# A change to a kernel

A Trainium2 kernel in raw Bass. Each change is traced through the code before it is run; then its result is given, and at the end why.

## The inputs

From the reference program:

~~~python
D_MODEL = 1024
BATCH = 1
SEQ = 1024
DEPTH = 2
GRID_W = 64
CTX_LEN = 256
EPS = 1e-6
NEG_INF = -1e30
HEAD_DIM = 64
N_Q_HEADS = (D_MODEL // 2) // HEAD_DIM
N_KV_HEADS = N_Q_HEADS // 4
Q_GROUP = N_Q_HEADS // N_KV_HEADS
WINDOW = 128
BLOCK = 128
ROPE_BASE = 10000.0
ATT_WIDTH = N_Q_HEADS * HEAD_DIM
KV_WIDTH = N_KV_HEADS * HEAD_DIM
GM_WIDTH = D_MODEL // 2
GM_GROUPS = 8
GM_GROUP_DIM = GM_WIDTH // GM_GROUPS
CHUNK = 128
Q_END = ATT_WIDTH
KV_END = Q_END + 2 * KV_WIDTH
IN_WIDTH = KV_END + 2 * GM_WIDTH
MIX_WIDTH = ATT_WIDTH + GM_WIDTH
POOL_SIZES = (2, 4, 8, 16)
POOL_GROUPS = len(POOL_SIZES)
POOL_GROUP_DIM = D_MODEL // POOL_GROUPS
D_FF_DENSE = 256 * ((8 * D_MODEL // 3 + 255) // 256)
N_EXPERTS = 8
TOP_K = 2
D_FF_EXPERT = 7 * D_MODEL // 2
N_EVEN = (DEPTH + 1) // 2
N_ODD = DEPTH // 2
kernel_name = "hybrid_window_gmlp_pool_moe_dit"
_drawn_inputs = setup_inputs
def setup_inputs(seed: int = 0) -> dict:
    key = jax.random.key(seed)
    ks = jax.random.split(key, 24)
    D = D_MODEL
    f32 = jnp.float32
    nrm = lambda k, shp, s: jax.random.normal(k, shp, f32) * s
    return {
        "x": nrm(ks[0], (BATCH, SEQ, D), 1.0),
        "c": nrm(ks[1], (BATCH, D), 1.0),
        "ctx": nrm(ks[2], (BATCH, CTX_LEN, D), 1.0),
        "c_ctx": nrm(ks[3], (D,), 1.0),
        "w_ada": nrm(ks[4], (DEPTH, D, 6 * D), D ** -0.5),
        "b_ada": nrm(ks[5], (DEPTH, 6 * D), 0.02),
        "w_in": nrm(ks[6], (N_EVEN, D, IN_WIDTH), D ** -0.5),
        "attn_sink": nrm(ks[7], (N_EVEN, N_Q_HEADS), 1.0),
        "gm_gain": 1.0 + nrm(ks[8], (N_EVEN, GM_WIDTH), 0.1),
        "gm_w_s": nrm(ks[9], (N_EVEN, GM_GROUPS, CHUNK, CHUNK), CHUNK ** -0.5),
        "gm_b_s": 1.0 + nrm(ks[10], (N_EVEN, GM_GROUPS, CHUNK), 0.1),
        "w_out": nrm(ks[11], (N_EVEN, MIX_WIDTH, D), MIX_WIDTH ** -0.5),
        "ffn_w_gate": nrm(ks[12], (N_EVEN, D, D_FF_DENSE), D ** -0.5),
        "ffn_w_up": nrm(ks[13], (N_EVEN, D, D_FF_DENSE), D ** -0.5),
        "ffn_w_down": nrm(ks[14], (N_EVEN, D_FF_DENSE, D), D_FF_DENSE ** -0.5),
        "pool_w": nrm(ks[15], (N_ODD, POOL_GROUPS, POOL_GROUP_DIM, POOL_GROUP_DIM), POOL_GROUP_DIM ** -0.5),
        "pool_scale": 1.0 + nrm(ks[16], (N_ODD, D), 0.1),
        "router_w": nrm(ks[17], (N_ODD, D, N_EXPERTS), D ** -0.5),
        "moe_w_gate": nrm(ks[18], (N_ODD, N_EXPERTS, D, D_FF_EXPERT), D ** -0.5),
        "moe_w_up": nrm(ks[19], (N_ODD, N_EXPERTS, D, D_FF_EXPERT), D ** -0.5),
        "moe_w_down": nrm(ks[20], (N_ODD, N_EXPERTS, D_FF_EXPERT, D), D_FF_EXPERT ** -0.5),
        "final_gain": 1.0 + nrm(ks[21], (D,), 0.1),
    }
def setup_inputs(seed=0):
    import zlib
    import numpy as np
    out = dict(_drawn_inputs(seed))
    spreads = {}
    factors = {'attn_sink': 31.127}
    for name, (base, spread) in spreads.items():
        noise = np.random.default_rng([zlib.crc32(name.encode()), seed]).standard_normal(out[name].shape)
        drawn = base * np.exp(spread * noise) if base else spread * noise
        out[name] = __import__('jax').numpy.asarray(drawn.astype(out[name].dtype))
    for name, factor in factors.items():
        out[name] = (out[name] * factor).astype(out[name].dtype)
    return out
~~~

## The kernel

This version passes the check below. Parts that the changes do not touch are left out, as marked.

~~~python
from contextlib import ExitStack
import numpy as np
import concourse.bass as bass
from concourse import mybir
P = 128
D = 1024
SEQ = 1024
CTX_LEN = 256
DEPTH = 2
GRID_W = 64
EPS = 1e-6
NEG_INF = -1e30
HEAD = 64
Q_HEADS = D // 2 // HEAD
KV_WIDTH = Q_HEADS // 4 * HEAD
Q_END = Q_HEADS * HEAD
KV_END = Q_END + 2 * KV_WIDTH
GM_GROUPS = 8
WINDOW = 128
POOL_SIZES = (2, 4, 8, 16)
ROPE_BASE = 10000.0
FF_DENSE = 2816
FF_EXPERT = 3584
N_EXPERTS = 8
TOP_K = 2
REST_VECTORS = [(0, v) for v in range(2, 6)] + [(1, v) for v in range(6)]
KD = D // P
TX = SEQ // P
TC = CTX_LEN // P
CHUNK_FF = 256
# ... lines 31 to 38 stand in the diff
LISTED_TILES = SLOT_TILES + TILES_PASS
def constants():
    f = np.float32
    out = {"ident": np.eye(P, dtype=f), "ones": np.ones((P, P), f)}
    axis = HEAD // 2
    inv = (f(ROPE_BASE) ** (-np.arange(0, axis, 2, dtype=f) / f(axis))).astype(f)
    t = np.arange(SEQ)
    angle = np.stack([(t // GRID_W).astype(f)[:, None] * inv, (t % GRID_W).astype(f)[:, None] * inv], 1)
    cos, sin = np.cos(angle).astype(f), np.sin(angle).astype(f)
    out["cos"] = np.stack([cos, cos], 2).reshape(SEQ, HEAD)
    out["sin"] = np.stack([-sin, sin], 2).reshape(SEQ, HEAD)
    q, k = np.arange(P)[:, None], np.arange(-P, 2 * P)[None, :]
    out["mask"] = np.where(abs(k - q) <= WINDOW, 0.0, NEG_INF).astype(f)
    full = np.zeros((len(POOL_SIZES), SEQ, SEQ), f)
    for g, w in enumerate(POOL_SIZES):
        for i in range(SEQ):
            lo, hi = max(i - w // 2, 0), min(i + (w - 1 - w // 2), SEQ - 1) + 1
            full[g, lo:hi, i] = f(1.0) / f(hi - lo)
            full[g, i, i] -= f(1.0)
    tile = [slice(i * P, (i + 1) * P) for i in range(TX)]
    out["band"] = np.stack([full[:, tile[i], tile[i]] for i in (0, 1, TX - 1)], 1)
    out["edge"] = np.stack([full[:, tile[0], tile[1]], full[:, tile[1], tile[0]]], 1)
    out["before"] = np.triu(np.ones((P, P), f), 1)
    out["count_up"] = np.arange(MAX_PASSES_PAD, dtype=f)
    out["width_starts"] = np.array((0,) + WIDTHS[:-1], f)
    out["half_starts"] = (np.arange(TOKENS // ROUND) * 2 * ROUND).astype(f)
# ... lines 65 to 71 left out
    def sem(name):
        used.append(nc.alloc_semaphore(f"{phase}_{name}"))
        return used[-1]
    ctx.callback(clear)
    return sem
def modulation_phase(nc, mod, dram, keep):
    F, R = mybir.dt.float32, mybir.dt.float32r
    ACT, ALU = mybir.ActivationFunctionType, mybir.AluOpType
    ctx = ExitStack()
    with ctx:
        def sb(n, s, d=F):
            return ctx.enter_context(nc.sbuf_tensor(f"mod_{n}", s, d))
# ... lines 84 to 88 left out
        sem = phase_semaphores(nc, ctx, "mod")
# ... lines 90 to 102 left out
        x_full = sb("x_full", [P, 2, TOKENS])
        wide_ps = [ps(f"wide{i}", [P, 512]) for i in range(2)]
        col_ps = [ps(f"col{i}", [P, 4, 2]) for i in range(2)]
        turn_ps = [ps(f"turn{i}", [P, TOKENS]) for i in range(3)]
        small_ld, x_ld = sem("small_ld"), [sem(f"x_ld{i}") for i in range(3)]
# ... lines 108 to 111 left out
        turned, whole, rounded, split = sem("turned"), sem("whole"), sem("rounded"), sem("split")
# ... lines 113 to 128 left out
        def _(pool):
            x_tiles = mod["x"].rearrange("a (t p) d -> p (a t) d", p=P)
            pool.dma_start(x_sb[:, 0:4, :], x_tiles[:, 0:4, :]).then_inc(x_ld[0], 16)
            pool.dma_start(x_sb[:, 4:TX, :], x_tiles[:, 4:TX, :]).then_inc(x_ld[1], 16)
            pool.dma_start(x_sb[:, TX:TX + TC, :], mod["ctx"].rearrange("a (t p) d -> p (a t) d", p=P)).then_inc(x_ld[2], 16)
# ... lines 134 to 173 left out
        def _(act):
            act.wait_ge(small_ld, 48)
            act.activation(c_silu[:, :, :], c_col[:, :, :], ACT.Silu).then_inc(silu, 1)
            for t in range(TX + TC):
                act.wait_ge(x_ld[min(t // 4, 2)], 16)
# ... lines 179 to 184 left out
            for t in range(TX + TC):
                act.activation(x_sb[:, t, :], x_sb[:, t, :], ACT.Copy, scale=rstd[:, t:t + 1]).then_inc(normed, 1)
            act.wait_ge(col_out, CHUNKS)
            i = 0
            for first, tiles, col in GROUPS:
                w = tiles * P
                for k in range(KD):
                    act.wait_ge(turned, i + 1)
                    if i >= 2:
                        act.wait_ge(split, i - 1)
# ... lines 195 to 198 left out
                    act.activation(keep["x_hi"][:, k, first * P:first * P + w], x_full[:, i % 2, 0:w], ACT.Copy)\
                       .then_inc(rounded, 1)
                    i += 1
        @block.vector
        def _(dve):
# ... lines 204 to 231 left out
            for first, tiles, _ in GROUPS:
                for k in range(KD):
                    dve.wait_ge(rounded, i + 1)
                    here = slice(first * P, (first + tiles) * P)
                    dve.tensor_tensor(keep["x_lo"][:, k, here], x_full[:, i % 2, 0:tiles * P],
                                      keep["x_hi"][:, k, here].bitcast(F), ALU.subtract).then_inc(split, 1)
                    i += 1
def projection_phase(nc, w_in, dram, keep):
    F, R = mybir.dt.float32, mybir.dt.float32r
    ACT, ALU = mybir.ActivationFunctionType, mybir.AluOpType
    ctx = ExitStack()
    with ctx:
        def sb(n, s, d=F):
            return ctx.enter_context(nc.sbuf_tensor(f"proj_{n}", s, d))
# ... lines 246 to 250 left out
        sem = phase_semaphores(nc, ctx, "proj")
        W = 256
        raw = [sb(f"raw{i}", [P, KD, W]) for i in range(2)]
        w_hi = [sb(f"w_hi{i}", [P, KD, W], R) for i in range(2)]
        w_lo = [sb(f"w_lo{i}", [P, KD, W], R) for i in range(2)]
# ... lines 256 to 264 left out
        rounded, split, mm, turned, turned_out, ready, chain, squared = (
            sem(n) for n in ("rounded", "split", "mm", "turned", "turned_out", "ready", "chain", "squared"))
# ... lines 267 to 275 left out
        def _(sp):
            rows = w_in.rearrange("a (k p) f -> p (a k) f", p=P)
            for i, piece in enumerate(PIECES):
                if i >= 2:
                    sp.wait_ge(split, i - 1)
                to, done = raw[i % 2], raw_ld[i % 2]
# ... lines 282 to 297 left out
        def _(pe):
# ... lines 299 to 308 left out
            for u, (i, t) in enumerate(UNITS):
                pe.wait_ge(split, i + 1)
# ... lines 311 to 324 left out
        def _(act):
            def round_piece(i):
# ... lines 327 to 329 left out
                act.activation(w_hi[i % 2][:, :, :], raw[i % 2][:, :, :], ACT.Copy).then_inc(rounded, 1)
            def copy_turned(u):
# ... lines 332 to 334 left out
                if piece[0] == "q":
                    to = keep["q_t"][:, 2 * int(piece[1]):2 * int(piece[1]) + 2, t * P:(t + 1) * P]
                    act.activation(to, turn_ps[i % 2][:, :, :], ACT.Copy, scale=float(HEAD) ** -0.5).then_inc(turned_out, 1)
                else:
                    act.activation(keep["k_t"][:, t * P:(t + 1) * P], turn_ps[i % 2][:, 0, :], ACT.Copy).then_inc(turned_out, 1)
# ... lines 340 to 359 left out
        def _(dve):
# ... lines 361 to 365 left out
            def rest(i):
                dve.wait_ge(rounded, i + 1)
                dve.tensor_tensor(w_lo[i % 2][:, :, :], raw[i % 2][:, :, :], w_hi[i % 2][:, :, :].bitcast(F), ALU.subtract)\
                   .then_inc(split, 1)
            def rotate(u, t, heads, to):
# ... lines 371 to 376 left out
                for s in range(2):
# ... lines 378 to 380 left out
                    last = dve.tensor_tensor(o, x, y.to_broadcast([P, heads, 2, HEAD // 4]), ALU.mult)
# ... lines 382 to 410 left out
def attention_phase(nc, sink, w_ada, dram, keep):
    F = mybir.dt.float32
    ACT, ALU, AX = mybir.ActivationFunctionType, mybir.AluOpType, mybir.AxisListType
    ctx = ExitStack()
    with ctx:
        def sb(n, s, d=F):
            return ctx.enter_context(nc.sbuf_tensor(f"att_{n}", s, d))
# ... lines 418 to 422 left out
        sem = phase_semaphores(nc, ctx, "att")
# ... lines 424 to 594 left out
        def _(act):
# ... lines 596 to 608 left out
            def divide(s):
# ... lines 610 to 614 left out
                act.activation(prob[b][:, 0:last - first], prob[b][:, 0:last - first], ACT.Copy, scale=inverse[b][:, :])\
                   .then_inc(scaled, 1)
                act.wait_ge(far_exp, s + 1)
                act.activation(prob[b][:, 3 * P:3 * P + CTX], prob[b][:, 3 * P:3 * P + CTX], ACT.Copy, scale=inverse[b][:, :])\
                   .then_inc(scaled, 1)
            def copy_turned(s):
# ... lines 621 to 626 left out
                act.activation(prob_t[g % 2][:, 0:(last - first) // P, h, :],
                               near_t[:, 0:last - first].rearrange("p (a q) -> p a q", q=P), ACT.Copy).then_inc(near_copied, 1)
                act.wait_ge(far_turned, s + 1)
                act.activation(prob_t[g % 2][:, 3:3 + TC, h, :], far_t[:, 0:CTX].rearrange("p (a q) -> p a q", q=P), ACT.Copy)\
# ... lines 631 to 639 left out
def modulation_rest_phase(nc, b_ada, w_out, dram, keep):
    F = mybir.dt.float32
    ACT, ALU = mybir.ActivationFunctionType, mybir.AluOpType
    ctx = ExitStack()
    with ctx:
        def sb(n, s):
            return ctx.enter_context(nc.sbuf_tensor(f"rest_{n}", s, F))
        sem = phase_semaphores(nc, ctx, "rest")
# ... lines 648 to 657 left out
        KB = 2
        BLOCKS = KD // KB
        raw = [sb(f"raw{i}", [P, KB, D]) for i in range(2)]
        raw_ld, rounded, split = [sem(f"raw_ld{i}") for i in range(2)], sem("rounded"), sem("split")
        block = ctx.enter_context(nc.Block())
        @block.sync
        def _(sp):
# ... lines 665 to 672 left out
            for b in range(BLOCKS):
                if b >= 2:
                    sp.wait_ge(split, b - 1)
                sp.dma_start(raw[b % 2][:, :, :], blocks[:, b * KB:(b + 1) * KB, :]).then_inc(raw_ld[b % 2], 16)
# ... lines 677 to 695 left out
        def _(act):
            for b in range(BLOCKS):
                act.wait_ge(raw_ld[b % 2], 16 * (b // 2 + 1))
                act.activation(keep["w_out_hi"][:, b * KB:(b + 1) * KB, :], raw[b % 2][:, :, :], ACT.Copy).then_inc(rounded, 1)
        @block.vector
        def _(dve):
# ... lines 702 to 709 left out
            for b in range(BLOCKS):
                dve.wait_ge(rounded, b + 1)
                dve.tensor_tensor(keep["w_out_lo"][:, b * KB:(b + 1) * KB, :], raw[b % 2][:, :, :],
                                  keep["w_out_hi"][:, b * KB:(b + 1) * KB, :].bitcast(F), ALU.subtract).then_inc(split, 1)
# ... lines 714 to 719 left out
def mixer_output_phase(nc, gm, dram, keep):
    F, R = mybir.dt.float32, mybir.dt.float32r
    ACT, ALU = mybir.ActivationFunctionType, mybir.AluOpType
    ctx = ExitStack()
    with ctx:
        def sb(n, s, d=F):
            return ctx.enter_context(nc.sbuf_tensor(f"mix_{n}", s, d))
# ... lines 727 to 731 left out
        sem = phase_semaphores(nc, ctx, "mix")
# ... lines 733 to 740 left out
        cat_hi = [sb(f"cat_hi{i}", [P, KD, P], R) for i in range(2)]
        cat_lo = [sb(f"cat_lo{i}", [P, KD, P], R) for i in range(2)]
# ... lines 743 to 751 left out
        ld, x_ld = sem("ld"), [sem(f"x_ld{i}") for i in range(2)]
# ... lines 753 to 765 left out
        def _(sp):
# ... lines 767 to 769 left out
            for t in range(TX):
                if t >= 2:
                    sp.wait_ge(x_ok, t - 1)
                sp.dma_start(x_in[t % 2][:, :], x_tiles[t]).then_inc(x_ld[t % 2], 16)
# ... lines 774 to 821 left out
        def _(act):
            for i in range(2):
                act.wait_ge(w_turned, i + 1)
                act.activation(w_s_t[:, 4 * i:4 * i + 4, :], turn_ps[i][:, :, :], ACT.Copy).then_inc(w_copied, 1)
            act.wait_ge(mean_ok, 1)
            act.activation(root[:, :], mean[:, :], ACT.Sqrt).then_inc(rooted, 1)
            def round_cat(t):
                for half in range(2):
# ... lines 830 to 833 left out
                    act.activation(cat_hi[t % 2][:, 4 * half:4 * half + 4, :], by_feature(t, half), ACT.Copy)\
                       .then_inc(cat_rounded, 1)
            def norm(t):
# ... lines 837 to 845 left out
                act.activation(x_norm[t % 2][:, :], x_new[t % 2][:, :], ACT.Copy, scale=srstd[:, t:t + 1]).then_inc(x_normed, 1)
# ... lines 847 to 852 left out
        def _(dve):
# ... lines 854 to 872 left out
            def rest_cat(t):
                for half in range(2):
                    dve.wait_ge(cat_rounded, 2 * t + half + 1)
                    dve.tensor_tensor(cat_lo[t % 2][:, 4 * half:4 * half + 4, :], by_feature(t, half),
                                      cat_hi[t % 2][:, 4 * half:4 * half + 4, :].bitcast(F), ALU.subtract).then_inc(cat_split, 1)
            def add(t):
# ... lines 879 to 886 left out
                dve.wait_ge(x_ld[t % 2], 16 * (t // 2 + 1))
# ... lines 888 to 906 left out
def pool_phase(nc, pool_w, pool_scale, ident, dram):
    F = mybir.dt.float32
    ACT, ALU = mybir.ActivationFunctionType, mybir.AluOpType
    ctx = ExitStack()
    with ctx:
        def sb(n, s, d=F):
            return ctx.enter_context(nc.sbuf_tensor(f"pool_{n}", s, d))
# ... lines 914 to 918 left out
        sem = phase_semaphores(nc, ctx, "pool")
# ... lines 920 to 1016 left out
        def _(act):
# ... lines 1018 to 1023 left out
            def copy(t):
                for half in range(2):
# ... lines 1026 to 1028 left out
                    act.activation(diff[t % 2][:, half * 512:(half + 1) * 512], diff_ps[half][:, :], ACT.Copy)\
                       .then_inc(copied, 1)
            def copy_turned(t):
                for half in range(2):
# ... lines 1033 to 1035 left out
                    act.activation(diff_t[t % 2][:, 4 * half:4 * half + 4, :], turn_ps[half][:, :, :], ACT.Copy)\
                       .then_inc(turned_out, 1)
            def norm(t):
# ... lines 1039 to 1043 left out
                act.activation(x_norm[t % 2][:, :], x[:, t, :], ACT.Copy, scale=rstd[:, TX + t:TX + t + 1]).then_inc(normed, 1)
# ... lines 1045 to 1091 left out
def routing_phase(nc, router_w, dram, keep):
    F, I = mybir.dt.float32, mybir.dt.int32
    ACT, ALU, AX = mybir.ActivationFunctionType, mybir.AluOpType, mybir.AxisListType
    ctx = ExitStack()
    with ctx:
        def sb(n, s, d=F):
            return ctx.enter_context(nc.sbuf_tensor(f"route_{n}", s, d))
# ... lines 1099 to 1103 left out
        sem = phase_semaphores(nc, ctx, "route")
        E = N_EXPERTS
        router = sb("router", [P, KD, E])
        before = sb("before", [P, P])
        ones = sb("ones", [P, P])
        expert_of = sb("expert_of", [P, E])
# ... lines 1110 to 1112 left out
        h = [sb(f"h{i}", [P, TOKENS]) for i in range(2 * KD)]
# ... lines 1114 to 1133 left out
        count, above, table_f = sb("count", [P, M]), sb("above", [P, M, len(WIDTHS)]), sb("table_f", [P, 2, M])
        width_of = sb("width_of", [P, len(WIDTHS)])
        half_of, halves = sb("half_of", [P, TOKENS // ROUND]), sb("halves", [P, E, TOKENS // ROUND])
        zeros = sb("zeros", [P, LISTED_TILES], I)
        turn_ps = [ps(f"turn{i}", [P, TOKENS]) for i in range(3)]
        logit_t_ps = [ps(f"logit_t{g}", [P, TOKENS]) for g in range(2)]
# ... lines 1140 to 1142 left out
        x_ld = [sem(f"x_ld{g}") for g in range(2)]
# ... lines 1144 to 1149 left out
        def _(sp):
            for g in range(2):
                sp.dma_start(x[:, 4 * g:4 * g + 4, :], dram["xn"][g * TOKENS:(g + 1) * TOKENS, :].rearrange("(t p) d -> p t d", p=P))\
                  .then_inc(x_ld[g], 16)
            for to, name in ((before[:, :], "before"), (ones[:, :], "ones"), (keep["tokens"][:, :], "tokens")):
                sp.dma_start(to, dram[name]).then_inc(ld, 16)
            sp.dma_start(expert_of[:, :], dram["count_up"][0:E].partition_broadcast(P)).then_inc(ld, 16)
# ... lines 1157 to 1167 left out
        def _(pe):
# ... lines 1169 to 1176 left out
            for g in range(2):
                pe.wait_ge(x_ld[g], 16)
# ... lines 1179 to 1207 left out
        def _(dve):
# ... lines 1209 to 1215 left out
            for g in range(2):
                dve.wait_ge(logit_t_mm, g + 1)
                dve.tensor_copy(logits_t[:, g * TOKENS:(g + 1) * TOKENS], logit_t_ps[g][0:E, :]).then_inc(logit_t_out, 1)
# ... lines 1219 to 1228 left out
            for i in range(TOP_K):
                m = dve.tensor_tensor(chosen[i][:, :, :], best_f[:, :, i:i + 1].to_broadcast([P, TX, E]),
                                      over_tiles(expert_of[:, :]), ALU.is_equal)
            link(m)
            dve.tensor_tensor(either[:, :, :], chosen[0][:, :, :], chosen[1][:, :, :], ALU.add).then_inc(either_ok, 1)
            dve.tensor_tensor(gap[:, :], best[:, :, 1], best[:, :, 0], ALU.subtract).then_inc(gap_ok, 1)
# ... lines 1235 to 1246 left out
            dve.tensor_scalar(small["over"][:, :], chose, float(TOKENS), None, ALU.is_gt)
            dve.tensor_tensor(halves[:, :, :], chose.unsqueeze(2).to_broadcast([P, E, TOKENS // ROUND]),
                              half_of[:, :].unsqueeze(1).to_broadcast([P, E, TOKENS // ROUND]), ALU.is_gt)
# ... lines 1250 to 1252 left out
            link(dve.tensor_scalar(small["gap2"][:, :], small["half"][:, :], float(-ROUND), float(TOKENS), ALU.mult, ALU.add))
            link(dve.tensor_tensor(small["gap2"][:, :], small["gap2"][:, :], small["over"][:, :], ALU.mult))
            link(dve.tensor_scalar(small["room"][:, :], small["gap2"][:, :], -1.0, float(TOKENS), ALU.mult, ALU.add))
# ... lines 1256 to 1258 left out
            link(dve.tensor_tensor(starts[:, :], ends[:, :], small["passes"][:, :], ALU.subtract))
# ... lines 1260 to 1262 left out
            link(dve.scalar_tensor_tensor(slots[:, :, :], over_tiles(starts[:, :]), float(TOKENS), ranks[:, :, :],
# ... lines 1264 to 1273 left out
            link(dve.tensor_tensor(part[:, :, :], by_expert(starts[:, :]), by_pass, ALU.subtract))
# ... lines 1275 to 1280 left out
            link(dve.tensor_tensor(part[:, :, :], here[:, :, :], by_expert(expert_of[:, :]), ALU.mult))
            dve.reduce_sum(table_f[:, 0, :], part[:, :, :], AX.X)
            link(dve.tensor_tensor(above[:, :, :], count[:, :].unsqueeze(2).to_broadcast([P, M, len(WIDTHS)]),
                                   width_of[:, :].unsqueeze(1).to_broadcast([P, M, len(WIDTHS)]), ALU.is_gt))
# ... lines 1285 to 1287 left out
def output_phase(nc, final_gain, dram, keep, out):
    F = mybir.dt.float32
    ACT, ALU = mybir.ActivationFunctionType, mybir.AluOpType
    ctx = ExitStack()
    with ctx:
        def sb(n, s, d=F):
            return ctx.enter_context(nc.sbuf_tensor(f"out_{n}", s, d))
        sem = phase_semaphores(nc, ctx, "out")
# ... lines 1296 to 1303 left out
        x_ld = [sem(f"x_ld{t}") for t in range(TX)]
# ... lines 1305 to 1308 left out
        def _(sp):
            sp.dma_start(gain[:, :], final_gain.partition_broadcast(P)).then_inc(ld, 16)
            for t in range(TX):
                sp.dma_start(x[:, t, :], dram["x3"][t * P:(t + 1) * P, :]).then_inc(x_ld[t], 16)
# ... lines 1313 to 1334 left out
        def _(dve):
            def add(t):
                dve.wait_ge(x_ld[t], 16)
# ... lines 1338 to 1344 left out
                dve.wait_ge(squared, t + 1)
                dve.tensor_scalar(mean[:, t:t + 1], sums[:, t:t + 1], 1.0 / D, EPS, ALU.mult, ALU.add).then_inc(mean_ok, 1)
                dve.wait_ge(rooted, t + 1)
                dve.reciprocal(rstd[:, t:t + 1], root[:, t:t + 1]).then_inc(ready, 1)
                dve.wait_ge(ready, t + 1)
                if t >= 2:
                    dve.wait_ge(stored[t % 2], 16 * (t // 2))
                dve.scalar_tensor_tensor(result[t % 2][:, :], x[:, t, :], rstd[:, t:t + 1], gain[:, :], ALU.mult, ALU.mult)\
                   .then_inc(done, 1)
            add(0)
            dve.wait_ge(ld, 16)
            for t in range(TX):
                if t + 1 < TX:
                    add(t + 1)
                norm(t)
def expert_mlp_phase(nc, name, shape, weights, columns, ident, rows_of, y_rows, table, prepare=None):
    F, R = mybir.dt.float32, mybir.dt.float32r
    ACT, ALU, AX = mybir.ActivationFunctionType, mybir.AluOpType, mybir.AxisListType
    passes, C = shape
    gate_w, up_w, down_w = weights
    ctx = ExitStack()
    with ctx:
        def sb(n, s, d=F):
# ... lines 1368 to 1383 stand in the diff
        x_full = h_full
        h = [sb(f"h{i}", [P, FB, 2, TOKENS], R) for i in range(2)]
        y_t = sb("y_t", [P, KD, TOKENS])
        y_out = sb("y_out", [P, 2, D])
        g_ps = [ps(f"g{f}") for f in range(FB)]
# ... lines 1389 to 1396 stand in the diff
        x_turned, x_rounded, x_whole, x_split = (sem(n) for n in ("x_t", "x_rnd", "x_wh", "x_spl"))
        g_done, u_done, silu_done, h_whole, h_rounded, h_split = (sem(n) for n in ("g_mm", "u_mm", "silu", "h_wh", "h_rnd", "h_spl"))
        halves_added, y_whole = sem("halves"), sem("y_wh")
        y_done, y_added, y_turned, y_left, y_right = (sem(n) for n in ("y_mm", "y_add", "y_t2", "y_l", "y_r"))
        W0, U0, X0, H0, Y0, A0, T0, O0 = 1, 2 * FB, KD, FB, 2 * KD, 4, KD, TILES_PASS
        block = ctx.enter_context(nc.Block())
        def each_pass(eng, body):
            if table is None:
                for p in range(passes):
                    body(p)
                return
            with eng.Fori(0, passes) as p:
                width_no = eng.value_load(table[0:1, 1, bass.ds(p, 1)], min_val=0, max_val=len(WIDTHS))
                with eng.If(width_no > 0):
                    body(p)
                    eng.nop()
        def each_width(eng, who, body):
            if table is None:
                for p in range(passes):
                    body(p, TOKENS, False)
                return
            this = bass.OrderedEngineSet([eng.engine])
            counter = nc.alloc_registers(f"{name}_{who}_pass", engines=this)
# ... lines 1420 to 1438 left out
            with nc.body(head, valid_engines=this):
                p = nc.snap(counter, min_val=0, max_val=passes - 1)
                width_no = eng.value_load(table[0:1, 1, bass.ds(p, 1)], min_val=0, max_val=len(WIDTHS))
                eng.br_cond(width_no <= 0, on_true=tail, on_false=node(1, len(WIDTHS)))
                tree(1, len(WIDTHS))
                with nc.body(tail, valid_engines=this):
                    nc.regs_add(counter, counter, 1)
                    nc.br_lt(counter, passes, on_true=head, on_false=f"{end}_far", engines=this)
                with nc.body(f"{end}_far", valid_engines=this):
                    eng.br(end)
                for k, width in enumerate(WIDTHS):
                    with nc.body(node(k + 1, k + 1), valid_engines=this):
                        body(p, width, 2 * width < TOKENS - 2 * ROUND)
                        eng.br(tail)
            nc.switch_bb(end)
        def has_next(p):
            return table is not None or p + 1 < passes
        def parity(p, c):
            return (c if table is not None else p * C + c) % 2
        def chunk_pairs(eng, p, first, last, body):
            pairs = (last - first + 1) // 2
            with eng.Fori(0, pairs) as i:
                body(2 * i + first, parity(p, first))
                body(2 * i + first + 1, parity(p, first + 1))
            for c in range(first + 2 * pairs, last + 1):
                body(c, parity(p, c))
        @block.sync
        def _(sp):
            def pick(w, expert, lo_row, rows, lo_col, cols):
# ... lines 1468 to 1500 stand in the diff
            pool.sem_inc(x_turned, X0)
            def fetch(p):
                pool.wait_ge(x_turned, p * KD + X0)
                for t in range(TILES_PASS):
                    rows_of(pool, p, t, x_rows[:, t, :]).then_inc(x_loaded, 16)
            def one_pass(p):
                if has_next(p):
                    fetch(p + 1)
            if prepare:
                prepare(pool)
            fetch(0)
            each_pass(pool, one_pass)
        @block.tensor
        def _(pe):
            pe.sem_inc(u_done, U0)
            pe.sem_inc(y_done, Y0)
            def turn_rows(p, k):
                if k == 0:
                    pe.wait_ge(x_loaded, (p + 1) * TILES_PASS * 16)
                    pe.wait_ge(silu_done, p * C * FB + H0)
                    pe.wait_ge(h_whole, p * C * FB + H0)
                if k >= 4:
                    pe.wait_ge(x_whole, p * KD + k - 3)
# ... lines 1524 to 1535 left out
            def hidden(p, c, par, width, narrow):
                n = p * C + c
                if type(c) is int and c == 0:
                    pe.wait_ge(x_split, (p + 1) * KD + 2)
                for f in range(FB):
                    for bank, w_hi, w_lo, split, freed, done in (
                            (g_ps[f], g_hi[par], g_lo[par], g_split, silu_done, g_done),
                            (u_ps[f], u_hi[par], u_lo[par], u_split, h_whole, u_done)):
                        if f == 0:
                            pe.wait_ge(split, n + W0 + 1)
                        pe.wait_ge(freed, n * FB + f - FB + 1 + H0)
# ... lines 1547 to 1550 left out
            def down(p, c, par, width, narrow, ready_next=False):
                n = p * C + c
# ... lines 1553 to 1557 left out
                pe.wait_ge(d_split, n + W0 + 1)
                pe.wait_ge(h_split, (n + 1) * FB + H0)
                for db in range(KD):
# ... lines 1561 to 1563 left out
                    for f in range(FB):
                        wh, wl = (w[:, f, db * P:(db + 1) * P] for w in (d_hi[par], d_lo[par]))
                        last = product(y_ps[db % 4], wh, wl, h[par][:, f, :, :], width, narrow, f == 0, f == FB - 1)
                    last.then_inc(y_done, 1)
# ... lines 1568 to 1574 left out
                    for half in range(2):
                        bank = y_ps[(2 * t + half) % 4]
                        for j in range(4):
                            last = pe.transpose(bank[:, j * P:(j + 1) * P], y_t[:, 4 * half + j, t * P:(t + 1) * P],
                                                ident[:, :])
                        final = t == tiles - 1 and half == 1
                        last.then_inc(y_turned, KD - (2 * tiles - 1) if final else 1)
            def one_pass(p, width, narrow):
                hidden(p, 0, parity(p, 0), width, narrow)
                def step(c, par):
                    hidden(p, c, par, width, narrow)
                    down(p, c - 1, 1 - par, width, narrow)
                chunk_pairs(pe, p, 1, C - 1, step)
                down(p, C - 1, parity(p, C - 1), width, narrow, has_next(p))
                turn_result(p, width)
            for k in range(KD):
                turn_rows(0, k)
            each_width(pe, "pe", one_pass)
        @block.scalar
        def _(act):
            act.sem_inc(silu_done, H0)
            act.sem_inc(y_left, O0)
            for i in range(2):
# ... lines 1598 to 1605 stand in the diff
            def round_u(p, c, par):
                n = p * C + c
                round_up(n, par, raw_u, u_hi, u_loaded, u_rounded, u_done, (n - 1) * FB + U0)
            def round_d(p, c, par):
                n = p * C + c
                round_up(n, par, raw_d, d_hi, d_loaded, d_rounded, y_done, (n - 1) * KD + Y0)
            def silu(p, c, f, width, narrow):
                n = p * C + c
                if narrow:
                    act.wait_ge(halves_added, 2 * (n * FB + f) + 1)
                    gate = h_full[:, f, 0:width]
                else:
                    act.wait_ge(g_done, n * FB + f + 1)
                    act.wait_ge(h_split, n * FB + f - FB + 1 + H0)
                    gate = g_ps[f][:, 0:width]
                act.activation(h_full[:, f, 0:width], gate, ACT.Silu).then_inc(silu_done, 1)
            def round_hidden(p, c, par, f, width):
                n = p * C + c
                act.wait_ge(h_whole, n * FB + f + 1 + H0)
                act.wait_ge(y_done, (n - 1) * KD + Y0)
                act.activation(h[par][:, f, 0, 0:width], h_full[:, f, 0:width], ACT.Copy).then_inc(h_rounded, 1)
            def ready_tokens(p):
                act.wait_ge(u_done, p * C * FB + U0)
                act.wait_ge(h_split, p * C * FB + H0)
                for k in range(KD):
# ... lines 1631 to 1635 left out
                    act.activation(x[:, k, 0, :], x_full[:, k % 2, :], ACT.Copy).then_inc(x_rounded, 1)
            def one_pass(p, width, narrow):
                def step(c, par, round_next=True):
                    if round_next:
                        round_g(p, c + 1, 1 - par)
                    silu(p, c, 0, width, narrow)
                    if round_next:
                        round_u(p, c + 1, 1 - par)
                    round_hidden(p, c, par, 0, width)
                    silu(p, c, 1, width, narrow)
                    round_hidden(p, c, par, 1, width)
                    round_d(p, c, par)
                chunk_pairs(act, p, 0, C - 2, step)
                step(C - 1, parity(p, C - 1), has_next(p))
# ... lines 1650 to 1652 left out
                for t in range(TILES_PASS):
                    if t < tiles:
                        act.wait_ge(y_turned, p * KD + 2 * t + 1 + T0)
                        act.wait_ge(y_stored[t % 2], (p * (TILES_PASS // 2) + t // 2 + 1) * 16)
                        act.activation(y_out[:, t % 2, 0:D // 2], y_ps[2 * t % 4][:, :], ACT.Copy)\
# ... lines 1658 to 1666 left out
            round_g(0, 0, 0)
            round_u(0, 0, 0)
            if table is not None:
                ready_tokens(0)
            each_width(act, "act", one_pass)
            ran = passes if table is None else act.value_load(table[0:1, 0, 15:16], min_val=1, max_val=passes)
            for i in range(2):
                act.wait_ge(y_stored[i], (ran * (TILES_PASS // 2) + 1) * 16)
            act.sem_inc(all_stored, 1)
        @block.vector
        def _(dve):
            if table is not None:
                dve.memset(y_t[:, :, :], 0.0).then_inc(y_added, A0)
                dve.wait_ge(y_added, A0)
            else:
                dve.sem_inc(y_added, A0)
            dve.sem_inc(g_split, W0)
            dve.sem_inc(u_split, W0)
            dve.sem_inc(d_split, W0)
            dve.sem_inc(h_whole, H0)
            dve.sem_inc(h_split, H0)
            dve.sem_inc(x_split, 2)
            dve.sem_inc(y_right, O0)
# ... lines 1690 to 1696 stand in the diff
                rest(p * C + c, par, raw_u, u_hi, u_lo, u_rounded, u_split)
            def rest_d(p, c, par):
                rest(p * C + c, par, raw_d, d_hi, d_lo, d_rounded, d_split)
            def add_halves(to, bank, width):
                dve.reduce_sum(to, bank[:, 0:2 * width].rearrange("p (s w) -> p w s", s=2), AX.X).then_inc(halves_added, 1)
            def add_gate(p, c, f, width):
                n = p * C + c
                dve.wait_ge(g_done, n * FB + f + 1)
                dve.wait_ge(h_split, n * FB + f - FB + 1 + H0)
                add_halves(h_full[:, f, 0:width], g_ps[f], width)
            def add_up(p, c, f, width):
                dve.wait_ge(u_done, (p * C + c) * FB + f + 1 + U0)
                add_halves(h_full[:, f, TOKENS // 2:TOKENS // 2 + width], u_ps[f], width)
            def whole(p, c, f, width, narrow):
                n = p * C + c
                up = u_ps[f][:, 0:width]
                if narrow:
                    up = h_full[:, f, TOKENS // 2:TOKENS // 2 + width]
                    dve.wait_ge(halves_added, 2 * (n * FB + f) + 2)
                dve.wait_ge(silu_done, n * FB + f + 1 + H0)
                dve.wait_ge(u_done, n * FB + f + 1 + U0)
                dve.tensor_tensor(h_full[:, f, 0:width], h_full[:, f, 0:width], up, ALU.mult)\
                   .then_inc(h_whole, 1)
            def rest_hidden(p, c, par, f, width):
                n = p * C + c
                dve.wait_ge(h_rounded, n * FB + f + 1)
                dve.tensor_tensor(h[par][:, f, 1, 0:width], h_full[:, f, 0:width], h[par][:, f, 0, 0:width].bitcast(F),
                                  ALU.subtract).then_inc(h_split, 1)
            def add(p, c, db, cols, first=False):
                n = p * C + c
                dve.wait_ge(y_done, n * KD + db + 1 + Y0)
# ... lines 1728 to 1735 left out
            def split_tokens(p, k):
                dve.wait_ge(x_rounded, p * KD + k + 1)
                dve.tensor_tensor(x[:, k, 1, :], x_full[:, k % 2, :], x[:, k, 0, :].bitcast(F),
                                  ALU.subtract).then_inc(x_split, 1)
            def one_pass(p, width, narrow):
                cols = 2 * width if narrow else width
                if not narrow and table is not None:
                    dve.sem_inc(halves_added, 2 * C * FB)
                def step(c, par, share=2, rest_next=True):
                    if narrow:
                        add_gate(p, c, 0, width)
                    if rest_next:
                        rest_g(p, c + 1, 1 - par)
                    if narrow:
                        add_up(p, c, 0, width)
                    whole(p, c, 0, width, narrow)
                    if narrow:
                        add_gate(p, c, 1, width)
                        rest_hidden(p, c, par, 0, width)
                    if rest_next:
                        rest_u(p, c + 1, 1 - par)
                    if narrow:
                        add_up(p, c, 1, width)
                    else:
                        rest_hidden(p, c, par, 0, width)
                    whole(p, c, 1, width, narrow)
                    if share == 1:
                        dve.wait_ge(y_turned, p * KD + T0)
                    if share:
                        for db in range(2):
                            add(p, c - 1, db, cols, share == 1)
                    rest_hidden(p, c, par, 1, width)
                    if share:
                        for db in range(2, 5):
                            add(p, c - 1, db, cols, share == 1)
                    rest_d(p, c, par)
                    if share:
                        for db in range(5, KD):
                            add(p, c - 1, db, cols, share == 1)
                step(0, parity(p, 0), 0)
                step(1, parity(p, 1), 1)
                chunk_pairs(dve, p, 2, C - 2, step)
                step(C - 1, parity(p, C - 1), 2, has_next(p))
# ... lines 1779 to 1781 left out
                for db in range(KD):
                    if has_next(p) and db + 2 < KD:
                        split_tokens(p + 1, db + 2)
                    add(p, C - 1, db, cols)
                if narrow:
                    dve.wait_ge(y_added, (p + 1) * C * KD + A0)
                    dve.tensor_tensor(y_t[:, :, 0:width], y_t[:, :, 0:width], y_t[:, :, width:cols], ALU.add)\
                       .then_inc(y_whole, 1)
                else:
                    dve.wait_ge(y_added, (p + 1) * C * KD + A0)
# ... lines 1792 to 1807 left out
def backbone(nc, a, tables, out):
    F, R, I = mybir.dt.float32, mybir.dt.float32r, mybir.dt.int32
# ... lines 1810 to 1814 left out
    with outer:
        outer.enter_context(nc.allow_non_contiguous_dma(reason="small vectors and tables, one number to a partition"))
        def sb(stack, n, s, d=F):
            return stack.enter_context(nc.sbuf_tensor(n, s, d))
# ... lines 1819 to 1834 left out
        with left:
# ... lines 1836 to 1838 left out
            with right:
                with tokens_side:
                    for name in ("x_hi", "x_lo"):
                        keep[name] = tokens_side.enter_context(nc.sbuf_tensor(name, [P, KD, SEQ + CTX_LEN], R))
# ... lines 1843 to 1850 left out
                with nc.sbuf_tensor("mod_sum", [P, len(REST_VECTORS), D], F) as keep["mod_sum"]:
                    with right_short:
                        attention_phase(nc, a["attn_sink"], a["w_ada"], dram, keep)
                    for name in ("w_out_hi", "w_out_lo"):
                        keep[name] = right.enter_context(nc.sbuf_tensor(name, [P, KD, D], R, side="right"))
# ... lines 1856 to 1861 left out
        expert_mlp_phase(nc, "ffn", (SEQ // TOKENS, FF_DENSE // CHUNK_FF), (a["ffn_w_gate"], a["ffn_w_up"], a["ffn_w_down"]),
# ... lines 1863 to 1878 left out
        experts = tuple(w.rearrange("a e r c -> (a e) r c") for w in (a["moe_w_gate"], a["moe_w_up"], a["moe_w_down"]))
        expert_mlp_phase(nc, "moe", (MAX_PASSES, FF_EXPERT // CHUNK_FF), experts, keep["moe_cols"], keep["ident"], slot_tile,
# ... lines 1881 to 1901 left out
~~~

## The check

Each version is built for the chip and then run in the instruction-level simulator with its race detector on. The run must end, and the outputs must be finite and agree with the reference within bounds. A version can fail by a data race, a semaphore race, a deadlock, NaN or inf, wrong values, a read of memory that it has not written, or a refusal by the build. The simulator fills memory that was never written with NaN and refuses most reads of bytes that still belong to an earlier tile.

## Change 1, to the kernel above

~~~diff
--- before.py
+++ after.py
@@ -31,8 +31,8 @@
 FB = CHUNK_FF // P
 TOKENS = 512
 TILES_PASS = TOKENS // P
-ROUND = 32
-WIDTHS = (128, 160) + tuple(range(256, TOKENS + 1, ROUND))
+ROUND = 16
+WIDTHS = (128, 144, 160) + tuple(range(256, TOKENS + 1, ROUND))
 MAX_PASSES = N_EXPERTS + (TOP_K * SEQ - N_EXPERTS) // TOKENS
 MAX_PASSES_PAD = 16
 SLOT_TILES = MAX_PASSES * TILES_PASS
@@ -1368,16 +1368,16 @@
             return ctx.enter_context(nc.sbuf_tensor(f"{name}_{n}", s, d))
         def ps(n):
             return ctx.enter_context(nc.psum_tensor(f"{name}_{n}", [P, TOKENS], F))
-        def in_place(n, s):
-            raw = nc.alloc_sbuf_tensor_at(f"{name}_raw_{n}", s, F, offset=nc.sbuf_base)
-            return sb(n, s, R), raw
         sem = phase_semaphores(nc, ctx, name)
+        raw_g = sb("raw_g", [P, KD, CHUNK_FF])
+        raw_u = sb("raw_u", [P, KD, CHUNK_FF])
+        raw_d = sb("raw_d", [P, FB, D])
         g_hi = [sb(f"g_hi{i}", [P, KD, CHUNK_FF], R) for i in range(2)]
-        g_lo, raw_g = zip(*(in_place(f"g_lo{i}", [P, KD, CHUNK_FF]) for i in range(2)))
+        g_lo = [sb(f"g_lo{i}", [P, KD, CHUNK_FF], R) for i in range(2)]
         u_hi = [sb(f"u_hi{i}", [P, KD, CHUNK_FF], R) for i in range(2)]
-        u_lo, raw_u = zip(*(in_place(f"u_lo{i}", [P, KD, CHUNK_FF]) for i in range(2)))
+        u_lo = [sb(f"u_lo{i}", [P, KD, CHUNK_FF], R) for i in range(2)]
         d_hi = [sb(f"d_hi{i}", [P, FB, D], R) for i in range(2)]
-        d_lo, raw_d = zip(*(in_place(f"d_lo{i}", [P, FB, D]) for i in range(2)))
+        d_lo = [sb(f"d_lo{i}", [P, FB, D], R) for i in range(2)]
         x_rows = sb("x_rows", [P, TILES_PASS, D])
         x = sb("x", [P, KD, 2, TOKENS], R)
         h_full = sb("h_full", [P, FB, TOKENS])
@@ -1389,8 +1389,7 @@
         u_ps = [ps(f"u{f}") for f in range(FB)]
         y_ps = [ps(f"y{i}") for i in range(4)]
         x_ps = [g_ps[0], u_ps[0], g_ps[1], u_ps[1]]
-        g_loaded, u_loaded, d_loaded = ([sem(f"{n}_ld{i}") for i in range(2)] for n in "gud")
-        x_loaded, all_stored = (sem(n) for n in ("x_ld", "all_st"))
+        g_loaded, u_loaded, d_loaded, x_loaded, all_stored = (sem(n) for n in ("g_ld", "u_ld", "d_ld", "x_ld", "all_st"))
         y_stored = [sem(f"y_st{i}") for i in range(2)]
         g_rounded, u_rounded, d_rounded = (sem(n) for n in ("g_rnd", "u_rnd", "d_rnd"))
         g_split, u_split, d_split = (sem(n) for n in ("g_spl", "u_spl", "d_spl"))
@@ -1468,33 +1467,33 @@
                 if table is None:
                     return w[0, bass.ds(lo_row, rows), bass.ds(lo_col, cols)]
                 return w[bass.ds(expert, 1), bass.ds(lo_row, rows), bass.ds(lo_col, cols)].rearrange("a r c -> (a r) c")
-            def load_in(p, c, par, expert):
+            def load_in(p, c, expert):
                 n = p * C + c
-                sp.wait_ge(u_done, (n - 1) * FB + U0)
-                sp.dma_start(raw_g[par][:, :, :], pick(gate_w, expert, 0, D, c * CHUNK_FF, CHUNK_FF)
-                             .rearrange("(k p) f -> p k f", p=P)).then_inc(g_loaded[par], 16)
-                sp.dma_start(raw_u[par][:, :, :], pick(up_w, expert, 0, D, c * CHUNK_FF, CHUNK_FF)
-                             .rearrange("(k p) f -> p k f", p=P)).then_inc(u_loaded[par], 16)
-            def load_down(p, c, par, expert):
-                sp.wait_ge(y_done, (p * C + c - 1) * KD + Y0)
-                sp.dma_start(raw_d[par][:, :, :], pick(down_w, expert, c * CHUNK_FF, CHUNK_FF, 0, D)
-                             .rearrange("(b p) d -> p b d", p=P)).then_inc(d_loaded[par], 16)
+                sp.wait_ge(g_split, n + W0)
+                sp.dma_start(raw_g[:, :, :], pick(gate_w, expert, 0, D, c * CHUNK_FF, CHUNK_FF)
+                             .rearrange("(k p) f -> p k f", p=P)).then_inc(g_loaded, 16)
+                sp.wait_ge(u_split, n + W0)
+                sp.dma_start(raw_u[:, :, :], pick(up_w, expert, 0, D, c * CHUNK_FF, CHUNK_FF)
+                             .rearrange("(k p) f -> p k f", p=P)).then_inc(u_loaded, 16)
+            def load_down(p, c, expert):
+                sp.wait_ge(d_split, p * C + c + W0)
+                sp.dma_start(raw_d[:, :, :], pick(down_w, expert, c * CHUNK_FF, CHUNK_FF, 0, D)
+                             .rearrange("(b p) d -> p b d", p=P)).then_inc(d_loaded, 16)
             def expert_of(p):
                 if table is None:
                     return 0
                 return sp.value_load(table[0:1, 0, bass.ds(p, 1)], min_val=0, max_val=gate_w.shape[0] - 1)
             def one_pass(p):
                 expert = expert_of(p)
-                def step(c, par):
-                    load_in(p, c, par, expert)
-                    load_down(p, c - 1, 1 - par, expert)
-                chunk_pairs(sp, p, 1, C - 1, step)
+                with sp.Fori(1, C) as c:
+                    load_in(p, c, expert)
+                    load_down(p, c - 1, expert)
                 if has_next(p):
-                    load_in(p + 1, 0, parity(p + 1, 0), expert_of(p + 1))
-                load_down(p, C - 1, parity(p, C - 1), expert)
+                    load_in(p + 1, 0, expert_of(p + 1))
+                load_down(p, C - 1, expert)
             if table is None:
                 sp.wait_ge(x_loaded, TILES_PASS * 16)
-            load_in(0, 0, 0, expert_of(0))
+            load_in(0, 0, expert_of(0))
             each_pass(sp, one_pass)
         @block.gpsimd
         def _(pool):
@@ -1598,8 +1597,8 @@
                 act.sem_inc(y_stored[i], 16)
             def round_up(n, par, raw, hi, loaded, rounded, freed, count):
                 act.wait_ge(freed, count)
-                act.wait_ge(loaded[par], (n - par) * 8 + 16)
-                act.activation(hi[par][:, :, :], raw[par][:, :, :], ACT.Copy).then_inc(rounded, 1)
+                act.wait_ge(loaded, (n + 1) * 16)
+                act.activation(hi[par][:, :, :], raw[:, :, :], ACT.Copy).then_inc(rounded, 1)
             def round_g(p, c, par):
                 n = p * C + c
                 round_up(n, par, raw_g, g_hi, g_loaded, g_rounded, u_done, (n - 1) * FB + U0)
@@ -1690,7 +1689,7 @@
             dve.sem_inc(y_turned, T0)
             def rest(n, par, raw, hi, lo, rounded, split):
                 dve.wait_ge(rounded, n + 1)
-                dve.tensor_tensor(lo[par][:, :, :], raw[par][:, :, :], hi[par][:, :, :].bitcast(F), ALU.subtract).then_inc(split, 1)
+                dve.tensor_tensor(lo[par][:, :, :], raw[:, :, :], hi[par][:, :, :].bitcast(F), ALU.subtract).then_inc(split, 1)
             def rest_g(p, c, par):
                 rest(p * C + c, par, raw_g, g_hi, g_lo, g_rounded, g_split)
             def rest_u(p, c, par):
~~~

### Trace

1. The diff in order.
- `ROUND` goes 32 to 16. `WIDTHS` becomes 128, 144, 160, then 256 to 512 by 16.
- `in_place` goes. `raw_g`, `raw_u`, `raw_d` become single separate SBUF tensors, and the `g_lo`, `u_lo`, `d_lo` pairs become plain tensors.
- `g_loaded`, `u_loaded`, `d_loaded` become one semaphore each.
- `load_in` and `load_down` wait on `g_split`, `u_split`, `d_split` in place of `u_done` and `y_done`. `one_pass` on SP uses `sp.Fori(1, C)`.
- `round_up` waits for `(n + 1) * 16` and reads `raw`. `rest` reads `raw`.

2. Widths. The second range has (512-256)/16+1 = 17 entries, so `len(WIDTHS)` is 20 where it was 11. `width_starts`, `width_of` and `above` all take that length from `WIDTHS`. `TOKENS // ROUND` is 32 and `half_starts` runs 0, 32, ... 992; `half_of` and `halves` take 32 too. For 700 chosen tokens, starts below 700 number 22, giving 22*16 = 352 per pass; two passes hold 704. For 1024, 32*16 = 512. `gap2` uses `float(-ROUND)`, so the numbers agree.

3. Is the narrow test still right? `2 * width < TOKENS - 2 * ROUND` is now 2w < 480: 128, 144 and 160 are narrow, 256 is not. Narrow up-data starts at column 256 of `h_full` and ends at 416 at most; the bank holds 2*160 = 320 columns, within 512. Count of tiles for 144 depends on left-out lines; their formula is not printed. `y_turned` sums to KD for any tile number.

4. Can a load overwrite `raw_g` before both readers finish? DVE starts with `dve.sem_inc(g_split, W0)`, W0 = 1. `load_in` waits `sp.wait_ge(g_split, n + W0)`. For n = 0 the wait is 1 and passes. For n = 1 it is 2, met by the split of chunk 0. For n = 13 it is 14, met by the split of chunk 12. The split follows `dve.wait_ge(rounded, n + 1)`, so the ACT read is finished as well. `u_split` and `d_split` follow the same count. Both readers are covered.

5. Can one loaded semaphore mix two DMAs? The Trainium skill page on DMA warns that two DMAs in flight on one semaphore can fill each other's count. Here chunk n+1 is issued only after the split of chunk n, which follows the ACT wait for `(n + 1) * 16`. At most one load per semaphore is in flight, and values rise 16, 32, 48 as expected.

6. Does the new order deadlock? SP issues in(1), down(0), in(2), down(1). in(1) needs split g 0 and u 0, which depend on the preloaded chunk 0. down(0) needs `d_split` >= 1, true at once. ACT step 0 rounds g 1, does SiLU, rounds u 1, then d 0. DVE step 0 splits g 1, u 1, then d 0. in(2) needs g 1 and u 1, both reached in step 0; down(1) needs d 0, reached at its end. In the middle, in(7) needs g 6 from step 5, and ACT asks for it in step 6. At the pass end, in(p+1, 0) needs the split of chunk C-1, done in step C-2, and down(C-1) needs d C-2, done there too. The chain advances.

7. Are `hi` and `lo` still protected? ACT waits `u_done` >= (n-1)*2+4, which means chunks up to n-2 are multiplied. `lo` is written after `rounded`, hence after the same wait. With `in_place` gone, `lo` no longer shares bytes with a DMA target. `y_done` with (n-1)*8+16 gives the same for `d_hi` and `d_lo`. No reader is left exposed.

8. The final prefetch when `table` is set: `has_next` is true, so chunk (p+1)*C is loaded, rounded and split. Each loaded count still has its ACT consumer. In the dense phase the last pass has no prefetch on any of the three engines.

9. Space per partition for the expert phase, in bytes. One g, u or d buffer is 8*256*4 = 8192, and 2*1024*4 = 8192 for d. Each weight family now has 2 hi, 2 lo and 1 raw: 40960. Three families: 122880. `x_rows` 16384 gives 139264. `x` 8*2*512*4 = 32768 gives 172032. `h_full` 4096 gives 176128. Two `h` of 8192 give 192512. `y_t` 16384 gives 208896. `y_out` 8192 gives 217088, which is 212 KiB.

10. Was the old total different? `in_place` put the raw tensor at `nc.sbuf_base`, the same bytes as the following `sb`, so raw cost nothing: 217088 - 24576 = 192512, or 188 KiB. The Trainium skill's SBUF page gives 224 KiB active per partition and about 208 KiB once the 16 KiB descriptor scratch is taken out, that is 212992 bytes. The new total is 4096 bytes above it, before `keep["ident"]` (512 bytes), the table and the column vectors.

11. Could something in the sum be shared? `x_full = h_full` is already counted once. Every other tensor is entered on `ctx`, so all live together until the phase ends. `tokens_side` and `right` in `backbone` are closed scopes and add nothing. Without the scratch reserve the limit would be 229376 bytes and the sum would fit; the "about" in the page leaves that doubt.

12. Weighing. Synchronisation and routing arithmetic both close: the split waits of step 4 cover the riskiest reuse. What remains is allocation, met while building and independent of schedule: 212 KiB plus resident tables against about 208 KiB. The forecast is a refusal for space, with the residual doubt being the exact allocator limit.

Verdict before the run: the build refuses it (chance of passing: 32 in 100).

### Result

The version passed the check. It also gave the right result on a Trainium2 chip.

## Why change 1 passed

A near version failed with a data race:

~~~text
RaceCondition: Single-core race (core 0)
WRITE(ffn_raw_g_lo0_6705) without proper synchronization with prior op READ(ffn_g_lo0) which is PE instruction #2669, but this WRITE is only synchronized with PE instructions through #2666. The current op is SDMA packets on HWDGE queue of SP (qSPDynamicHW) engines 0,1,2,3,4,5,6,7,8,9,10,11,12,13,14,15 (#91 on engine 0).
Prior Instruction I-6894 :  PE Matmult out=[dt.float32@ffn_g0_set:[[512, 128], [1, 512]]] in=[dt.float32r@ffn_x_set:[[8192, 128], [1, 512]], dt.float32r@ffn_g_lo0_set:[[2048, 128], [1, 128]]] start_tensor_calc=False stop_tensor_calc=False tile_size=(128, 128) tile_position=(0, 0) 
[cut]
~~~

From that version to this one (the hunks that bear on the fault; 3 others are left out):

~~~diff
--- before.py
+++ after.py
@@ -1369,14 +1369,14 @@
         def ps(n):
             return ctx.enter_context(nc.psum_tensor(f"{name}_{n}", [P, TOKENS], F))
-        def in_place(n, s):
-            raw = nc.alloc_sbuf_tensor_at(f"{name}_raw_{n}", s, F, offset=nc.sbuf_base)
-            return sb(n, s, R), raw
         sem = phase_semaphores(nc, ctx, name)
+        raw_g = sb("raw_g", [P, KD, CHUNK_FF])
+        raw_u = sb("raw_u", [P, KD, CHUNK_FF])
+        raw_d = sb("raw_d", [P, FB, D])
         g_hi = [sb(f"g_hi{i}", [P, KD, CHUNK_FF], R) for i in range(2)]
-        g_lo, raw_g = zip(*(in_place(f"g_lo{i}", [P, KD, CHUNK_FF]) for i in range(2)))
+        g_lo = [sb(f"g_lo{i}", [P, KD, CHUNK_FF], R) for i in range(2)]
         u_hi = [sb(f"u_hi{i}", [P, KD, CHUNK_FF], R) for i in range(2)]
-        u_lo, raw_u = zip(*(in_place(f"u_lo{i}", [P, KD, CHUNK_FF]) for i in range(2)))
+        u_lo = [sb(f"u_lo{i}", [P, KD, CHUNK_FF], R) for i in range(2)]
         d_hi = [sb(f"d_hi{i}", [P, FB, D], R) for i in range(2)]
-        d_lo, raw_d = zip(*(in_place(f"d_lo{i}", [P, FB, D]) for i in range(2)))
+        d_lo = [sb(f"d_lo{i}", [P, FB, D], R) for i in range(2)]
         x_rows = sb("x_rows", [P, TILES_PASS, D])
         x = sb("x", [P, KD, 2, TOKENS], R)
@@ -1469,15 +1468,16 @@
                     return w[0, bass.ds(lo_row, rows), bass.ds(lo_col, cols)]
                 return w[bass.ds(expert, 1), bass.ds(lo_row, rows), bass.ds(lo_col, cols)].rearrange("a r c -> (a r) c")
-            def load_in(p, c, par, expert):
+            def load_in(p, c, expert):
                 n = p * C + c
-                sp.wait_ge(u_split, n - 1 + W0)
-                sp.dma_start(raw_g[par][:, :, :], pick(gate_w, expert, 0, D, c * CHUNK_FF, CHUNK_FF)
-                             .rearrange("(k p) f -> p k f", p=P)).then_inc(g_loaded[par], 16)
-                sp.dma_start(raw_u[par][:, :, :], pick(up_w, expert, 0, D, c * CHUNK_FF, CHUNK_FF)
-                             .rearrange("(k p) f -> p k f", p=P)).then_inc(u_loaded[par], 16)
-            def load_down(p, c, par, expert):
-                sp.wait_ge(y_done, (p * C + c - 1) * KD + Y0)
-                sp.dma_start(raw_d[par][:, :, :], pick(down_w, expert, c * CHUNK_FF, CHUNK_FF, 0, D)
-                             .rearrange("(b p) d -> p b d", p=P)).then_inc(d_loaded[par], 16)
+                sp.wait_ge(g_split, n + W0)
+                sp.dma_start(raw_g[:, :, :], pick(gate_w, expert, 0, D, c * CHUNK_FF, CHUNK_FF)
+                             .rearrange("(k p) f -> p k f", p=P)).then_inc(g_loaded, 16)
+                sp.wait_ge(u_split, n + W0)
+                sp.dma_start(raw_u[:, :, :], pick(up_w, expert, 0, D, c * CHUNK_FF, CHUNK_FF)
+                             .rearrange("(k p) f -> p k f", p=P)).then_inc(u_loaded, 16)
+            def load_down(p, c, expert):
+                sp.wait_ge(d_split, p * C + c + W0)
+                sp.dma_start(raw_d[:, :, :], pick(down_w, expert, c * CHUNK_FF, CHUNK_FF, 0, D)
+                             .rearrange("(b p) d -> p b d", p=P)).then_inc(d_loaded, 16)
             def expert_of(p):
                 if table is None:
@@ -1599,6 +1598,6 @@
             def round_up(n, par, raw, hi, loaded, rounded, freed, count):
                 act.wait_ge(freed, count)
-                act.wait_ge(loaded[par], (n - par) * 8 + 16)
-                act.activation(hi[par][:, :, :], raw[par][:, :, :], ACT.Copy).then_inc(rounded, 1)
+                act.wait_ge(loaded, (n + 1) * 16)
+                act.activation(hi[par][:, :, :], raw[:, :, :], ACT.Copy).then_inc(rounded, 1)
             def round_g(p, c, par):
                 n = p * C + c
@@ -1691,5 +1690,5 @@
             def rest(n, par, raw, hi, lo, rounded, split):
                 dve.wait_ge(rounded, n + 1)
-                dve.tensor_tensor(lo[par][:, :, :], raw[par][:, :, :], hi[par][:, :, :].bitcast(F), ALU.subtract).then_inc(split, 1)
+                dve.tensor_tensor(lo[par][:, :, :], raw[:, :, :], hi[par][:, :, :].bitcast(F), ALU.subtract).then_inc(split, 1)
             def rest_g(p, c, par):
                 rest(p * C + c, par, raw_g, g_hi, g_lo, g_rounded, g_split)
~~~

The easiest place to break is reuse of the staging and `g_lo` bytes. A DMA into `raw_g` must follow the readers of those bytes. In the near version `in_place` put `raw_g[par]` on the bytes of `g_lo[par]`, and `load_in` waited only `sp.wait_ge(u_split, n - 1 + W0)`. That proves the DVE splits through chunk n-2, not the matmuls of chunk n-2 that still read `g_lo[par]`. The message names exactly this: a WRITE to `ffn_raw_g_lo0` on SP's queue against PE's READ of `ffn_g_lo0`, PE #2669, with synchronisation only through #2666. The kernel before change 1 was protected by `sp.wait_ge(u_done, (n - 1) * FB + U0)`.

Here `raw_g` is its own tensor, read by ACT and DVE only. `sp.wait_ge(g_split, n + W0)` with W0 = 1 needs n splits, so chunk n-1 has been split, and each split follows `rounded`. The PE hazard moves to DVE's write of `lo[par]`. It follows `rounded`, which follows ACT's wait on `u_done` for (n-1)*2+4, with 4 preset: n-1 chunks, 0 to n-2, are multiplied. `d_lo` has the same through `y_done`. The rule, that a write must be ordered after every reader of its bytes, comes from the code and message.

The trace in hindsight. Step 12 went wrong by turning step 10's estimate into a refusal. The sum recounts correctly: 3*40960 + 16384 + 32768 + 4096 + 16384 + 16384 + 8192 = 217088 bytes, before resident tensors. It was compared with 212992, taken from the SBUF page's "≈208 KiB usable", as though that were the builder's exact limit. The build accepted the kernel and the chip ran it, so the page's usable figure, which takes out a 16 KiB scratch, is not this kernel's limit. The page's active size, 229376 bytes, leaves 12288 bytes over the sum. The kernel itself sets `dynamic_dma_scratch_size=8192`, 8 KiB where the page takes out 16 KiB; the builder's exact limit is not shown by any run. Step 11 raised this very doubt, and it was given too little weight against a synchronisation case that had closed.

Steps 4 to 8 hold: the split counts, the single load in flight per semaphore, the chain of steps and the `lo` protection recount correctly. Step 2's 17 + 3 = 20 widths and 22*16 = 352 are also right.

To carry over. When a DMA staging buffer stops sharing bytes with an operand of the matmul, check that its reuse wait covers the engines that read it, and that the engine now writing the operand still waits for the matmuls. Do not treat the page's approximate usable SBUF size as a refusal threshold when the sum lies between it and the active size, without first checking which descriptor scratch the kernel asks for (`dynamic_dma_scratch_size`).
